# A change to a kernel

A Trainium2 kernel in raw Bass. Each change is traced through the code before it is run; then its result is given, and at the end why.

## The inputs

From the reference program:

~~~python
D_MODEL = 1024
BATCH = 1
SEQ = 256
DEPTH = 2
N_A_LAYERS = DEPTH // 2
N_B_LAYERS = DEPTH - N_A_LAYERS
N_DENSE = (DEPTH + 1) // 2
N_MOE = DEPTH // 2
CONV_K = 31
N_HEADS = 16
HEAD_DIM = D_MODEL // N_HEADS
MOBA_BLOCK = 256
MOBA_TOPK = 3
Q_CHUNK = 32
D_FF = ((8 * D_MODEL // 3 + 255) // 256) * 256
N_EXPERTS = 8
TOP_K_EXPERTS = 2
D_FF_EXPERT = 7 * D_MODEL // 2
ALPHA = (2.0 * DEPTH) ** 0.25
BETA = (8.0 * DEPTH) ** -0.25
LN_EPS = 1e-5
NEG_INF = -1e30
ADA_INIT = 0.5
DEPTH_2 = 1
CHUNK = 64
N_PREV_CHUNKS = 8
BAND = (N_PREV_CHUNKS + 1) * CHUNK
HEAD_DIM_2 = 64
N_HEADS_ATTN = 8
N_HEADS_RWKV = 8
D_ATTN = N_HEADS_ATTN * HEAD_DIM_2
D_RWKV = N_HEADS_RWKV * HEAD_DIM_2
REL_CLIP = 128
DECAY_LORA = 64
AAA_LORA = 64
MV_LORA = 32
GATE_LORA = 160
N_GROUPS = 4
EXPERTS_PER_GROUP = 8
N_EXPERTS_2 = N_GROUPS * EXPERTS_PER_GROUP
TOP_K_IN_GROUP = 2
D_EXPERT = 256
D_PLE = 256
DEEPNORM_ALPHA = (2 * DEPTH_2) ** 0.25
DEEPNORM_BETA = (8 * DEPTH_2) ** -0.25
Q0 = 0
def setup_inputs(seed=0):
    out = dict(first_inputs(seed))
    for name, value in second_inputs(seed + 1).items():
        if name != "x":
            out[name + "_2"] = value
    return out
def setup_inputs(seed=0):
    import zlib
    import numpy as np
    out = dict(_drawn_inputs(seed))
    spreads = {}
    factors = {'ada_b': 3.056,
     'conv_in_b': 4.486,
     'conv_dw_b': 4.397,
     'conv_norm_b': 5.362,
     'conv_out_b': 3.159,
     'kv_ada_b': 4.901,
     'router_b': 2.863,
     'rel_bias_2': 36.92,
     'decay_up_2': 7.658,
     'aaa_base_2': 6.919,
     'k_k_2': 54.183,
     'k_a_2': 8.0,
     'r_k_2': 3.43,
     'gn_g_2': 29.677,
     'gn_b_2': 38.956,
     'router_grp_bias_2': 8.0,
     'router_exp_bias_2': 21.713,
     'w_branch_attn_2': 2.682}
    for name, (base, spread) in spreads.items():
        noise = np.random.default_rng([zlib.crc32(name.encode()), seed]).standard_normal(out[name].shape)
        drawn = base * np.exp(spread * noise) if base else spread * noise
        out[name] = jnp.asarray(drawn.astype(out[name].dtype))
    for name, factor in factors.items():
        out[name] = (out[name] * factor).astype(out[name].dtype)
    return out
~~~

## The kernel

This version passes the check below. Parts that the changes do not touch are left out, as marked.

~~~python
import math
from contextlib import ExitStack
import concourse.bass as bass
from concourse import mybir
F32 = mybir.dt.float32
F32R = mybir.dt.float32r
I32 = mybir.dt.int32
ALU = mybir.AluOpType
ACT = mybir.ActivationFunctionType
AX = mybir.AxisListType.X
P = 128
UNIT = 2048
# ... lines 13 to 18 left out
class Tally:
# ... lines 20 to 22 left out
        self.banks, self.rot, self.occupant = {}, {}, {}
    def sem(self, name):
        if name not in self.sems:
            self.sems[name] = self.ctx.enter_context(self.nc.semaphore(name.replace(" ", "_")))
        return self.sems[name]
    def mark(self, label, sem, value):
        self.marks[label] = (sem, value)
    def at(self, label):
        if label not in self.marks and not self.known:
            return self.sem("stored"), 1
        sem, value = self.marks.get(label) or self.known[label]
        return self.sem(sem), value
class Engine:
    def __init__(self, tally, eng, name):
        self.t, self.eng, self.name = tally, eng, name
        self.stage = "start"
        self.last = None
    def tick(self, label=None):
        name = f"{self.name} {self.stage}"
        self.t.count[name] = self.t.count.get(name, 0) + 1
        self.last = (name, self.t.count[name])
        if label:
            self.t.mark(label, *self.last)
        return self.t.sem(name)
    def own(self):
        return self.t.sem(self.last[0]), self.last[1]
# ... lines 49 to 61 left out
    at, n = {}, 0
# ... lines 63 to 68 left out
        at[name] = n
        n += rows
    return at, n
def block_pair(nc, A, out, known):
    D, S = 1024, A["x"].shape[1]
    KT, TT = D // P, S // P
# ... lines 75 to 87 left out
    def add(key, w, c0, cols=256, kt=KT, split=True, r0=0):
        src = w[r0:r0 + kt * P, c0:c0 + cols].rearrange("(k p) n -> p k n", p=P)
        units.append((key, split, kt, cols, src))
# ... lines 91 to 101 left out
            add(("conv a", j), w, 256 * j)
        add(("conv g", j), w, D + 256 * j)
    ada(0, 2, 6)
    for j in range(4):
        add(("ada", 2, j), A["kv_ada_w"], 256 * j, split=False)
    for j in range(4):
        add(("conv_out", j), A["conv_out_w"][0], 256 * j)
    for j in range(4, 8):
        add(("ada", 2, j), A["kv_ada_w"], 256 * j, split=False)
    w13, w2 = A["ffn_w13"][0], A["ffn_w2"][0]
# ... lines 112 to 118 stand in the diff
    for j in range(NP):
        add(("ffn a", j), w13, 256 * j)
        add(("ffn b", j), w13, FF + 256 * j)
        if j:
            down(j - 1)
    down(NP - 1)
    ada(1, 1, 2)
    for j in range(4):
        add(("k", j), A["w_kv"], 256 * j)
    for j in range(4):
# ... lines 129 to 184 left out
    at_unit = {u[0]: n for n, u in enumerate(units)}
# ... lines 186 to 190 left out
    for u in units:
        split_before.append(split_before[-1] + u[1])
    with ExitStack() as ctx:
        T = Tally(nc, ctx, known)
        def sb(name, shape, dt=F32):
            return ctx.enter_context(nc.sbuf_tensor(name, shape, dt))
        raw_at = -(-nc.sbuf_base // 32) * 32
        ring_raw = sb("ring_raw", [P, RAW, UNIT])
        ring_hi = sb("ring_hi", [P, SPLIT, UNIT], F32R)
        ring_lo = sb("ring_lo", [P, SPLIT, UNIT], F32R)
        bank = [ctx.enter_context(nc.psum_tensor(f"bank{i}", [P, 512], F32)) for i in range(8)]
        xT = sb("xT", [P, KT, S])
        arena = nc.sbuf_base
        Hh, Hl = sb("Hh", [P, KT, S], F32R), sb("Hl", [P, KT, S], F32R)
        g_at = nc.sbuf_base
# ... lines 206 to 211 stand in the diff
        xg_hi = nc.alloc_sbuf_tensor_at("xg_hi", [P, 8, KT, P], F32R, offset=arena)
        xg_lo = nc.alloc_sbuf_tensor_at("xg_lo", [P, 8, KT, P], F32R, offset=arena + 4 * 8 * KT * P)
        cols = sb("cols", [P, KT, NROW])
        mods = sb("mods", [P, NV, KT])
        uT_at = nc.sbuf_base
        uT = sb("uT", [P, KT, PAD + S])
        psel = nc.alloc_sbuf_tensor_at("psel", [P, TT, 8 * P], F32R, offset=uT_at)
        gb = sb("gb", [P, KT])
        ident = sb("ident", [P, P])
# ... lines 221 to 224 left out
        stat = nc.alloc_sbuf_tensor_at("stat", [P, 2, S], F32, offset=mh_at)
        gg = nc.alloc_sbuf_tensor_at("gg", [P, 4, S], F32, offset=mh_at)[:, :, :]
# ... lines 227 to 235 left out
        before = sb("before", [P, P])
# ... lines 237 to 242 left out
        convd = nc.alloc_sbuf_tensor_at("convd", [P, KT, S], F32, offset=pselT_at)
        relb = nc.alloc_sbuf_tensor_at("relb", [P, HEADS2, S], F32, offset=pselT_at)
        held = {k: raw_at + 4 * UNIT * (at_unit[("w_out", k)] % RAW) for k in range(2)}
        XA2 = nc.alloc_sbuf_tensor_at("XA2", [P, HEADS2, 64], F32, offset=held[0])
        ZV2 = nc.alloc_sbuf_tensor_at("ZV2", [P, 512], F32, offset=held[0] + 4096)
        ArbT2 = nc.alloc_sbuf_tensor_at("ArbT2", [P, HEADS2, P], F32, offset=held[1])
        ArkT2 = nc.alloc_sbuf_tensor_at("ArkT2", [P, HEADS2, P], F32, offset=held[1] + 4096)
# ... lines 250 to 268 left out
        def weights(n):
            key, split, kt, c, _ = units[n]
            if split:
                s = split_before[n] % SPLIT
                return view(ring_hi, s, kt, c), view(ring_lo, s, kt, c)
            return view(ring_raw, n % RAW, kt, c), None
# ... lines 275 to 278 left out
        def take(pe, job, group="A"):
            i = T.rot.get(group, 0)
            T.rot[group] = i + 1
            b = GROUPS[group][i % len(GROUPS[group])]
            if T.occupant.get(b):
                pe.eng.wait_ge(*T.at("ev " + T.occupant[b]))
            T.occupant[b] = job
            T.banks[job] = b
            return bank[b]
        def ps(job):
            return bank[T.known.get("bank", {}).get(job, 0)]
# ... lines 290 to 348 left out
        def split_hi(act, upto):
            while nxt["act"] <= min(upto, len(units) - 1):
# ... lines 351 to 354 left out
                key, split, kt, c, _ = units[n]
# ... lines 356 to 363 left out
        def split_lo(dve, upto):
            while nxt["dve"] <= min(upto, len(units) - 1):
# ... lines 366 to 369 left out
                key, split, kt, c, _ = units[n]
# ... lines 371 to 382 left out
        def attention(pe, name, heads, Q, K, V, between=None):
# ... lines 384 to 405 left out
            def values(j):
# ... lines 407 to 410 left out
                for n in range(2):
                    h = 2 * j + n
                    mm(b[half(h)[1], 0:S], V[:, 0, 64 * h:64 * h + 64], prT[:, h % 3, 0:2 * P], start=True, stop=False,
                       skip_group_check=True)
                for n in range(2):
                    h = 2 * j + n
                    mm(b[half(h)[1], P:S], V[:, 1, 64 * h:64 * h + 64], prT[:, h % 3, 2 * P:3 * P], start=False,
                       stop=True, skip_group_check=True).then_inc(pe.tick(f"mm {name} o {h}"), 1)
# ... lines 419 to 428 left out
        def lora_pe(pe):
            mm = nc.tensor.matmul
            blk = lambda w, j, i: w[:, (2 * j + i) * P:(2 * j + i + 1) * P]
# ... lines 432 to 442 left out
        def gate_lora_pe(pe):
            mm = nc.tensor.matmul
            blk = lambda w, j, i: w[:, (2 * j + i) * P:(2 * j + i + 1) * P]
# ... lines 446 to 457 left out
        def head_sums_pe(pe, name, tile, ready):
            pe.eng.wait_ge(*T.at("head mask"))
            pe.eng.wait_ge(*T.at(ready))
# ... lines 461 to 465 left out
        def rwkv_pe(pe):
# ... lines 467 to 485 left out
            def tok(a):
                cs = slice(a * P, (a + 1) * P)
# ... lines 488 to 490 left out
            def outer(a, name, l, rr):
                cs = slice(a * P, (a + 1) * P)
# ... lines 493 to 552 left out
            def state_p(c):
# ... lines 554 to 556 left out
                for h in range(HEADS2):
                    r, i, _ = of_head(h)
# ... lines 559 to 561 left out
            def state_u(c):
                b0, _ = by_chunk(c)
# ... lines 564 to 573 left out
            def state_s(c):
                b0, _ = by_chunk(c)
# ... lines 576 to 587 left out
            def y_v(a):
# ... lines 589 to 591 left out
                for h in range(HEADS2):
                    mm(out_block(a, h), Vtok[:, a, 64 * h:64 * h + 64], ArkT[a][:, h, :], start=h < 2, stop=False,
                       skip_group_check=True)
            def y_s(c):
                _, t64 = by_chunk(c)
                a = c // 2
                pe.eng.wait_ge(*T.at(f"S {c}"))
                for h in range(HEADS2):
                    r, i, _ = of_head(h)
                    o = ps_y[a][r, i * P + 64 * (c % 2):i * P + 64 * (c % 2) + 64]
                    mm(o, Sc[r, i, :], rt_[r, i, t64], start=False, stop=False,
                       skip_group_check=True).then_inc(pe.tick(f"mm ys {c}"), 1)
            def y_u(a):
# ... lines 605 to 607 left out
                for h in range(HEADS2):
                    last = mm(out_block(a, h), U[:, 64 * h:64 * h + 64], ArbT[a][:, h, :], start=False, stop=True,
                              skip_group_check=True)
# ... lines 611 to 671 left out
        def shift_act(act):
            run = nc.scalar.activation
            act.eng.wait_ge(*T.at("mix 7"))
            run(tB[0:64, 7, :], tB[0:64, 4, :], ACT.Tanh).then_inc(act.tick("tanh w"), 1)
            run(tB[:, 5:7, :], tB[:, 5:7, :], ACT.Sigmoid).then_inc(act.tick("sigmoid g"), 1)
# ... lines 677 to 713 left out
        def rwkv_act(act):
# ... lines 715 to 761 left out
            run(gate_b[:, 0:4, :], gate_raw, ACT.Copy).then_inc(act.tick("gate raw"), 1)
# ... lines 763 to 785 left out
            act.eng.wait_ge(*T.at("gate raw"))
            for j in range(2):
                s = slice(4 * j, 4 * j + 4)
                run(gate_b[:, s, :], gate_b[:, s, :], ACT.Sigmoid).then_inc(act.tick("gate b"), 1)
# ... lines 790 to 795 left out
            for j in range(2):
                act.eng.wait_ge(*T.at(f"y out {j}"))
                s = slice(2 * j, 2 * j + 2)
                run(Hl[:, s, :], yw[:, s, :], ACT.Copy).then_inc(act.tick(f"hi wb {2 * j}"), 1)
# ... lines 800 to 808 left out
        def decay_dve(dve):
# ... lines 810 to 816 left out
            for k in range(4):
                for c in range(4):
                    cs = slice(64 * c, 64 * c + 64)
                    nc.vector.tensor_tensor_scan(uF[:, 256 * k + 64 * c:256 * k + 64 * c + 64],
                                                          ones[:, 0:64], wide[:, k, cs], 0.0, ALU.mult, ALU.add).then_inc(dve.tick(), 1)
# ... lines 822 to 868 left out
        def rwkv_dve(dve):
# ... lines 870 to 957 left out
            def y_lo(j):
                s, l = slice(2 * j, 2 * j + 2), slice(4 + 2 * j, 6 + 2 * j)
                dve.eng.wait_ge(*T.at(f"hi wb {2 * j}"))
                tt(Hl[:, l, :], yw[:, s, :], Hl[:, s, :].bitcast(F32), ALU.subtract).then_inc(dve.tick(f"lo wb {j}"), 1)
# ... lines 962 to 987 left out
        def tok_parts(m, j):
            s = (split_before[m.first] + 2) % SPLIT
            both = [ring[:, s, :].rearrange("p (a d) -> p a d", a=TT) for ring in (ring_hi, ring_lo)]
# ... lines 991 to 1000 left out
        def moe_pe(pe, m, H, counted=None):
# ... lines 1002 to 1065 left out
            def up(n, what, o):
# ... lines 1067 to 1072 left out
                wh, wl = (by_k(w) for w in halves(i))
# ... lines 1074 to 1079 left out
            def turn(n):
# ... lines 1081 to 1086 left out
                last.then_inc(pe.tick(f"mm {nm} turn {n}"), 1)
            def down(n):
# ... lines 1089 to 1097 left out
                for h, c in order:
                    i = m.unit(n, 4 + h)
                    wh, wl = (w.rearrange("p (k n) -> p k n", n=D) for w in halves(i))
                    o, ns = bank[DOWN + c][:, :], slice(512 * c, 512 * c + 512)
                    for k in range(2):
# ... lines 1103 to 1106 left out
                        last = mm(o, mh_hi[:, 2 * h + k, :], wl[:, k, ns], start=False, stop=end,
                                  skip_group_check=True)
                    if c:
                        finish(last, i, f"{nm} down {n}")
                    elif n == m.N - 1 and h:
                        last.then_inc(pe.tick(f"{nm} down half"), 1)
# ... lines 1113 to 1186 left out
        def moe_act(act, m, ahead=None, shifted=None):
# ... lines 1188 to 1193 left out
            def silu(n):
# ... lines 1195 to 1197 left out
                run(gate_act[n % 2], bank[gate_bank(n)][:, :], ACT.Silu).then_inc(act.tick(f"{nm} silu {n}"), 1)
            def turned(n):
                eng.wait_ge(*T.at(f"mm {nm} turn {n}"))
                run(mh_hi, bank[TURN][:, :].rearrange("p (k s) -> p k s", k=4), ACT.Copy)\
                    .then_inc(act.tick(f"{nm} turned_hi {n}"), 1)
            def y_hi(g):
                for c in range(2):
                    eng.wait_ge(*T.at(f"{nm} down half" if g == m.NG - 1 and c == 0 else f"{nm} down {(g + 1) * m.per - 1}"))
# ... lines 1206 to 1215 left out
            for j in range(4):
                act.eng.wait_ge(*T.at(f"mm {nm} tok {j}"))
                dst, _, src = tok_parts(m, j)
# ... lines 1219 to 1262 left out
        def moe_dve(dve, m, z, counted=None):
# ... lines 1264 to 1322 left out
            both = lambda t: t.unsqueeze(1).to_broadcast([P, TT, E])
# ... lines 1324 to 1328 left out
            tt(cum, cb[:, 0:2 * E].rearrange("p (a e) -> p a e", a=TT), both(off), ALU.add).then_inc(dve.tick(), 1)
            dve.eng.wait_ge(*dve.own())
            stt(has, cum, SLOTS - 0.5, sel[:, :, 0:E], ALU.is_lt, ALU.mult).then_inc(dve.tick(), 1)
            tt(slot, cum, both(first_slot[nm][:, :]), ALU.add).then_inc(dve.tick(), 1)
# ... lines 1333 to 1341 left out
            for hf in range(2):
                cs = slice(512 * hf, 512 * hf + 512)
                for a in range(TT):
                    ts(psel[:, a, cs], slots[:, cs], rmax[:, a, 7:8], None, ALU.is_equal).then_inc(dve.tick(), 1)
# ... lines 1346 to 1402 left out
            def hidden(n):
                eng.wait_ge(*T.at(f"{nm} silu {n}"))
                eng.wait_ge(*T.at(f"{nm} up {n} 3"))
                if n >= 2:
                    eng.wait_ge(*T.at(f"mm {nm} turn {n - 2}"))
                g, src = n // m.per, bank[value_bank(n)]
                w = 512 if m.G == 1 else 256
                for e in range(512 // w):
                    cs = slice(e * w, (e + 1) * w)
# ... lines 1412 to 1519 left out
        def rest_dve(dve, m, z, again=None):
# ... lines 1521 to 1524 left out
            with when_full(dve, m):
# ... lines 1526 to 1553 left out
                for k in range(KT):
                    z(k, tC[:, k, :]).then_inc(R("dve"), 1)
# ... lines 1556 to 1576 left out
        def conv_dve(dve, blocks, done, count=None):
            left = [(k, i) for i in range(TAPS) for k in blocks if (k, i) not in done][:count]
            for k, i in left:
# ... lines 1580 to 1582 left out
                else:
                    dve.eng.wait_ge(*done[k, i - 1])
                    ins = nc.vector.scalar_tensor_tensor(tA[:, k, :], uT[:, k, i:i + S],
# ... lines 1586 to 1611 left out
        def softmax_exp(act, name, heads, dst, between=None):
# ... lines 1613 to 1678 left out
        def _(eng):
# ... lines 1680 to 1684 left out
            def load(n):
                _, _, kt, c, src = units[n]
# ... lines 1687 to 1715 left out
            def spread():
                sp.eng.wait_ge(*T.at("m1 done"))
                sp.eng.wait_ge(*T.at("rel ready"))
# ... lines 1719 to 1777 left out
        def _(eng):
# ... lines 1779 to 1848 left out
            eng.tensor_copy(rel[:, 0:P - 1], rel[:, P - 1:P].to_broadcast([HEADS2, P - 1])).then_inc(pool.tick("rel ready"), 1)
# ... lines 1850 to 1868 left out
        def _(eng):
            pe = Engine(T, eng, "pe")
            mm = nc.tensor.matmul
            def ready(n):
                if units[n][1]:
                    pe.eng.wait_ge(T.sem("hi_done"), split_before[n] + 1)
                    pe.eng.wait_ge(T.sem("lo_done"), split_before[n] + 1)
                else:
                    landed(pe, n)
            def unit_end(ins, n, job=None):
                ins.then_inc(T.sem("unit_done"), 1)
                if job:
                    T.mark("mm " + job, "unit_done", done_at(n))
            def columns(key, job, Xh, Xl, fresh=None, group="A"):
                n = at_unit[key]
                kt, c = units[n][2], units[n][3]
                jobs = [job] if c <= 2 * P else [f"{job}.{i}" for i in range(c // (2 * P))]
                banks = [take(pe, i, group) for i in jobs]
                ready(n)
                wh, wl = weights(n)
                for blk in range(c // P):
                    o = banks[blk // 2][:, (blk % 2) * S:(blk % 2 + 1) * S]
                    for k in range(kt):
                        if fresh and blk == 0:
                            pe.eng.wait_ge(*T.at(f"hi {fresh} {k // 2 if fresh == 'convo' else k}"))
                            pe.eng.wait_ge(*T.at(f"lo {fresh} {k if fresh == 'a1 o' else k // 2}"))
                        cs = slice(blk * P, (blk + 1) * P)
                        mm(o, wh[:, k, cs], Xh[:, k, :], start=(k == 0), stop=False)
                        mm(o, wh[:, k, cs], Xl[:, k, :], start=False, stop=False)
                        last = mm(o, wl[:, k, cs], Xh[:, k, :], start=False, stop=(k == kt - 1))
                unit_end(last, n)
                for i in jobs:
                    T.mark("mm " + i, "unit_done", n + 1)
            def columns_by_block(named, Xh, Xl, fresh):
                ns = [at_unit[key] for key, _ in named]
                banks = [take(pe, job) for _, job in named]
                for k in range(KT):
                    pe.eng.wait_ge(*T.at(f"hi {fresh} {k // 2 if fresh == 'convo' else k}"))
                    pe.eng.wait_ge(*T.at(f"lo {fresh} {k // 2}"))
                    for n, b, (_, job) in zip(ns, banks, named):
                        if k == 0:
                            ready(n)
                        wh, wl = weights(n)
                        for blk in range(2):
                            o, cs = b[:, blk * S:(blk + 1) * S], slice(blk * P, (blk + 1) * P)
                            mm(o, wh[:, k, cs], Xh[:, k, :], start=(k == 0 and blk == 0), stop=False,
                               skip_group_check=True)
                            mm(o, wh[:, k, cs], Xl[:, k, :], start=False, stop=False, skip_group_check=True)
                            last = mm(o, wl[:, k, cs], Xh[:, k, :], start=False, stop=(k == KT - 1),
# ... lines 1918 to 1923 stand in the diff
                ready(n)
                wh, wl = weights(n)
                kt, c = units[n][2], units[n][3]
                for t in range(TT):
                    o = b[:, t * c:(t + 1) * c]
                    ts = slice(t * P, (t + 1) * P)
                    for k in range(kt):
                        mm(o, Xh[:, k, ts], wh[:, k, :], start=(k == 0), stop=False)
                        mm(o, Xl[:, k, ts], wh[:, k, :], start=False, stop=False)
                        last = mm(o, Xh[:, k, ts], wl[:, k, :], start=False, stop=(k == kt - 1))
                unit_end(last, n, job)
            to_turn = []
            def adaptive(l, j, turned):
                n = at_unit[("ada", l, j)]
                if j % 2 == 0:
                    take(pe, f"ada {l} {j // 2}")
                b = bank[T.banks[f"ada {l} {j // 2}"]]
                ready(n)
                w, _ = weights(n)
                for k in range(KT):
                    q = 32 * (k % 4)
                    last = mm(b[q:q + 32, (j % 2) * 256:(j % 2) * 256 + 256], cpad[:, k, :], w[:, k, :],
                              start=(k < 4), stop=(k >= 4), skip_group_check=True)
                unit_end(last, n, f"ada {l} {j // 2}" if j % 2 else None)
# ... lines 1948 to 1951 left out
            def turn_row(turned):
# ... lines 1953 to 1958 left out
                last.then_inc(pe.tick(f"mm turn {l} {p}"), 1)
            def transposes(job, pairs, group="A"):
                b = take(pe, job, group)
# ... lines 1962 to 1964 left out
            def keep_busy(n, group="A"):
# ... lines 1966 to 1968 left out
                for _ in range(n):
                    mm(bank[b][:, 0:P], ident[:, :], means[:, :], start=True, stop=True)
            pe.keep_busy = keep_busy
            def ln_stats(name, z, before=0, behind=0, order=range(KT), between=None, summed=False):
# ... lines 1973 to 1975 left out
                b = take(pe, "ln " + name)
                if summed:
                    pe.eng.wait_ge(*T.at(f"sum {name} 2"))
# ... lines 1979 to 2022 left out
            def conv_a_0(b, blk, k0):
                wh, wl = weights(at_unit["conv a", 0])
                o, cs = b[:, blk * S:(blk + 1) * S], slice(blk * P, (blk + 1) * P)
# ... lines 2026 to 2048 left out
            for what, which in conv_order:
# ... lines 2050 to 2062 left out
                for tap in (i, i + 1):
# ... lines 2064 to 2066 left out
                    for r in range(2):
                        rows = slice(64 * r, 64 * r + 64)
                        at = rows if tap == i else slice(64 - 64 * r, 128 - 64 * r)
                        last = mm((dw if tap == i else dx)[at, 0:S], diag[k, tap][rows, :], uT[rows, k, tap:tap + S],
                                  start=(i == 0), stop=(tap + 2 > last_tap(k)), skip_group_check=True)
# ... lines 2072 to 2078 left out
            for j in range(4):
                if j:
                    columns(("conv_out", j), f"out0 {j}", Gh, Gl)
                else:
                    columns_by_block([(("conv_out", 0), "out0 0")], Gh, Gl, "convo")
                    b3 = take(pe, "turn kv", "B")
                    for _ in range(2):
# ... lines 2086 to 2089 left out
            pe.stage = "ffn"
            acc = []
            late = list(range(4))
            def turned(l, p):
                if p % 2 == 0:
                    take(pe, f"turn {l} {p // 2}", "C" if p == 10 else "A")
                return bank[T.banks[f"turn {l} {p // 2}"]][:, 4 * (p % 2):4 * (p % 2) + 4]
            def ffn_down(j):
                n = at_unit[("ffn2", j)]
                if j == 0:
                    acc.extend(take(pe, f"ffn acc {i}", "D") for i in range(4))
                pe.eng.wait_ge(*T.at(f"fh {j}"))
                pe.eng.wait_ge(*T.at(f"fl {j}"))
                ready(n)
                wh, wl = weights(n)
                for cb in range(KT):
                    cs = slice(cb * P, (cb + 1) * P)
                    o = acc[cb // 2][:, (cb % 2) * S:(cb % 2 + 1) * S]
                    for k in range(2):
                        g = 2 * (j % 4) + k
                        first = j == 0 and cb % 2 == 0 and k == 0
                        end = j == NP - 1 and k == 1
                        mm(o, wh[:, k, cs], Gh[:, g, :], start=first, stop=False, skip_group_check=True)
                        mm(o, wh[:, k, cs], Gl[:, g, :], start=False, stop=False, skip_group_check=True)
# ... lines 2114 to 2134 stand in the diff
            ln_stats("ln1", tA, between=lambda: adaptive(1, 6, None))
            adaptive(1, 7, None)
            turn_row(turned)
            turn_row(turned)
            keep_busy(8)
            pe.stage = "attn"
            columns_by_block([(("k", j), f"k {j}") for j in range(2)], Hh, Hl, "kv")
            for j in range(2, 4):
                columns(("k", j), f"k {j}", Hh, Hl)
            for j in range(4):
                rows_of(("v", j), f"v {j}", Hh, Hl)
            pe.eng.wait_ge(*T.at("Gh q"))
            pe.eng.wait_ge(*T.at("Gl q"))
            for j in range(4):
                columns(("q", j), f"q {j}", Gh, Gl)
# ... lines 2150 to 2154 left out
            attention(pe, "a1", HEADS, tD, tB, tC[:, :, :].rearrange("p (a k) t -> p a (k t)", a=TT), between)
            for j in range(4):
                columns(("wo", j), f"wo {j}", Hh, Hl, None if j else "a1 o")
# ... lines 2158 to 2169 left out
            columns_by_block([(("rw", j), f"rw {j}") for j in range(2)], Hh, Hl, "b2")
            for j in range(2, 8):
                columns(("rw", j), f"rw {j}", Hh, Hl)
            for j in range(2):
                rows_of(("v2", j), f"v2 {j}", Hh, Hl)
            lora_pe(pe)
            columns(("q2", 0), "q2 0", Hh, Hl)
            gate_lora_pe(pe)
            columns(("q2", 1), "q2 1", Hh, Hl)
            head_sums_pe(pe, "ss", norms, "k squared")
            for j in range(2):
                columns(("k2", j), f"k2 {j}", Hh, Hl)
            columns(("ga", 0), "ga 0", Hh, Hl)
            head_sums_pe(pe, "rk", wide, "r k")
            for j in range(1, 4):
                columns(("ga", j), f"ga {j}", Hh, Hl)
# ... lines 2186 to 2198 left out
            pe.eng.wait_ge(*T.at("Hl mix"))
# ... lines 2200 to 2208 left out
            def projected(i):
# ... lines 2210 to 2212 left out
                wh, wl = weights(n)
                for blk in (2 * i, 2 * i + 1):
                    o, cs = b[:, (blk % 2) * S:(blk % 2 + 1) * S], slice(blk * P, (blk + 1) * P)
# ... lines 2216 to 2239 left out
        def _(eng):
# ... lines 2241 to 2267 left out
            def row_out(l, p, ahead=2):
# ... lines 2269 to 2271 left out
                if n >= 3:
                    act.eng.wait_ge(*T.at("mm turn %d %d" % pairs[n - 3]))
# ... lines 2274 to 2277 left out
            run(cpad[:, :, 0], ps("ccol")[:, 0:KT], ACT.Silu).then_inc(act.tick("ev ccol"), 1)
# ... lines 2279 to 2336 left out
            for j in range(4):
                split_hi(act, at_unit[("conv g", j)] + 2)
                act.eng.wait_ge(*T.at(f"mm conv g {j}"))
                for b in range(2):
                    k = 2 * j + b
                    run(tC[:, k, :], ps(f"conv g {j}")[:, b * S:(b + 1) * S], ACT.Sigmoid,
                                 bias=col("conv_in_b", k, 1)).then_inc(act.tick(f"ev conv g {j}"), 1)
                T.mark(f"gate {j}", *act.last)
# ... lines 2345 to 2347 left out
            for j in range(4):
                act.eng.wait_ge(*T.at(f"normed conv {j}"))
                for k in (2 * j, 2 * j + 1):
                    run(tD[:, k, :], tA[:, k, :], ACT.Silu, bias=col("conv_norm_b", k),
# ... lines 2352 to 2358 left out
            def gated(l, v, key, job, bias=None):
                for j in range(4):
                    split_hi(act, at_unit[(key, j)] + 2)
                    if key == "wo" and j == 3:
# ... lines 2363 to 2365 left out
                    for b in range(2):
                        k = 2 * j + b
                        run(tB[:, k, :], ps(f"{job} {j}")[:, b * S:(b + 1) * S], ACT.Identity,
# ... lines 2369 to 2372 left out
            split_hi(act, at_unit[("ffn b", 0)])
            ln("ln0")
            affine_hi("ffnin", "ln0", Hh, range(0, 4))
            row_out(2, 2, 0)
            affine_hi("ffnin", "ln0", Hh, range(4, 6))
            row_out(2, 3, 0)
            affine_hi("ffnin", "ln0", Hh, range(6, KT))
            act.stage = "ffn"
            late = list(range(4))
# ... lines 2382 to 2400 stand in the diff
                                row_out(1, i // 2)
            split_hi(act, at_unit[("k", 1)])
            for i in range(4):
                act.eng.wait_ge(*T.at(f"ffn down {NP - 1}"))
                act.eng.wait_ge(*T.at("mods 0 5"))
                for b in range(2):
                    k = 2 * i + b
                    run(tB[:, k, :], ps(f"ffn acc {i}")[:, b * S:(b + 1) * S], ACT.Identity,
                                 scale=mod(0, 5, k)).then_inc(act.tick(f"ev ffn acc {i}"), 1)
                T.mark(f"gated ffn {i}", *act.last)
# ... lines 2411 to 2420 left out
            for j in range(4):
# ... lines 2422 to 2425 left out
                run(tB[:, 2 * j:2 * j + 2, :], ps(f"k {j}")[:, :].rearrange("p (k t) -> p k t", k=2),
                             ACT.Copy).then_inc(act.tick(f"ev k {j}"), 1)
                T.mark(f"a1 kT {j}", *act.last)
            V = tC[:, :, :].rearrange("p (a k) t -> p a (k t)", a=TT)
# ... lines 2430 to 2485 left out
            for key, dst, sc in (("q2", Q2, 0.125), ("k2", K2, 1.0)):
                for j in range(2):
                    split_hi(act, at_unit[(key, j)] + 2)
                    act.eng.wait_ge(*T.at(f"mm {key} {j}"))
                    run(dst[:, 2 * j:2 * j + 2, :],
                                 ps(f"{key} {j}")[:, :].rearrange("p (k t) -> p k t", k=2), ACT.Copy, scale=sc).then_inc(act.tick(f"ev {key} {j}"), 1)
# ... lines 2492 to 2562 left out
        def _(eng):
# ... lines 2564 to 2639 left out
            def sum_of_blocks(name, j):
                dve.eng.wait_ge(*dve.own())
                tt(tC[:, 0:2, :], tA[:, 0:2, :] if j == 1 else tC[:, 0:2, :], tA[:, 2 * j:2 * j + 2, :], ALU.add)\
                    .then_inc(dve.tick(f"sum {name} {j}"), 1)
            def residual(name, job, key, l=None):
                for j in range(4):
# ... lines 2646 to 2650 left out
                    for k in (2 * j, 2 * j + 1):
                        stt(tA[:, k, :], xT[:, k, :], ALPHA, tB[:, k, :], ALU.mult, ALU.add).then_inc(dve.tick(f"z {name} {k}"), 1)
# ... lines 2653 to 2663 left out
            def biased(job, vectors):
                for i, (l, v) in enumerate(vectors):
                    dve.eng.wait_ge(*T.at(f"mm turn {l} {2 * v + 1}"))
                for i, (l, v) in enumerate(vectors):
                    row = ROW["ada_b"] + VEC(l, v) if l < 2 else ROW["kv_ada_b"] + v
                    tt(mods[:, VEC(l, v), :], ps(job)[:, 8 * i:8 * i + 8], cols[:, :, row], ALU.add)\
                        .then_inc(dve.tick("ev " + job), 1)
                for l, v in vectors:
                    T.mark(f"mods {l} {v}", *dve.last)
            def first_half(h):
                for v in range(2):
                    dve.eng.wait_ge(*T.at(f"mm turn 0 {2 * v + h}"))
                for v in range(2):
                    s = slice(4 * h, 4 * h + 4)
                    tt(mods[:, VEC(0, v), s], ps(f"turn first {h}")[:, 4 * v:4 * v + 4],
                       cols[:, s, ROW["ada_b"] + VEC(0, v)], ALU.add).then_inc(dve.tick(f"ev turn first {h}"), 1)
# ... lines 2680 to 2682 left out
            for j in range(4):
# ... lines 2684 to 2690 left out
                s = slice(2 * j, 2 * j + 2)
                dve.eng.wait_ge(*T.at(f"hi conv {2 * j + 1}"))
                dve.eng.wait_ge(*dve.own())
                tt(Hl[:, s, :], tD[:, s, :], Hh[:, s, :].bitcast(F32), ALU.subtract).then_inc(dve.tick(f"lo conv {j}"), 1)
                if j == 1:
                    split_lo(dve, at_unit[("conv a", 0)])
            T.mark("Hl conv", *dve.last)
            done = {}
            for j in range(4):
                split_lo(dve, at_unit[("conv g", j)] + 2)
                dve.eng.wait_ge(*T.at(f"mm conv a {j}"))
                dve.eng.wait_ge(*T.at(f"gate {j}"))
                dve.eng.wait_ge(*T.at("u padded"))
                for b in range(2):
                    k = 2 * j + b
                    stt(uT[:, k, PAD:PAD + S], ps(f"conv a {j}")[:, b * S:(b + 1) * S],
                                 col("conv_in_b", k), tC[:, k, :], ALU.add, ALU.mult).then_inc(dve.tick(f"ev conv a {j}"), 1)
# ... lines 2708 to 2714 left out
            def in_conv_norm():
                split_lo(dve, at_unit[("conv_out", 0)])
                biased("turn rest", [(0, v) for v in range(2, 6)])
            ln("conv", None, in_conv_norm)
            halves_lo("convo", Gl, tD, Gh)
            split_lo(dve, at_unit[("conv_out", 1)])
            T.mark("Gl conv", *dve.last)
            dve.eng.wait_ge(*T.at("mods 0 2"))
            tt(gb[:, :], cols[:, :, ROW["conv_out_b"]], mods[:, VEC(0, 2), :], ALU.mult).then_inc(dve.tick("gb"), 1)
            fold_in("ffnin")
            residual("ln0", "out0", "conv_out")
            ln("ln0", None, lambda: split_lo(dve, at_unit[("ffn b", 0)]), ("ffnin", tD, Hl, Hh))
            T.mark("Hl ffn", *dve.last)
            biased("turn kv", [(2, 0), (2, 1)])
            affine("ln_g", "ln_b", 0)
            dve.stage = "ffn"
            for j in range(NP + 1):
                if j < NP:
# ... lines 2733 to 2746 stand in the diff
                                ALU.subtract).then_inc(dve.tick(f"fl {j}"), 1)
            split_lo(dve, at_unit[("k", 1)])
            fold_in("kv")
            residual("ln1", "ffn", None)
            ln("ln1", low=("kv", tD, Hl, Hh))
            dve.stage = "attn"
            T.mark("Hl kv", *dve.last)
            biased("turn 1 1", [(1, 1)])
            dve.eng.wait_ge(*dve.own())
            fold_in("q")
            dve.eng.wait_ge(*dve.own())
            split_lo(dve, at_unit[("k", 2)])
            affine_lo("q", tB, Gl, Gh, range(0, 3))
            split_lo(dve, at_unit[("k", 3)])
            affine_lo("q", tB, Gl, Gh, range(3, 4))
# ... lines 2762 to 2764 left out
            for key in ("k", "v", "q"):
                for j in range(4):
                    split_lo(dve, at_unit[(key, j)] + (2 if key == "q" and j == 3 else 2))
            def between(i):
                if i >= 5 and (i - 5) % 4 == 0 and i <= 13:
                    v = 2 + (i - 5) // 4
                    biased(f"turn 1 {v}", [(1, v)])
                if i == 18:
                    split_lo(dve, at_unit[("wo", 0)])
            softmax_rest(dve, "a1", HEADS, lambda h, c0, w: (alibi[:, c0:c0 + w], 2.0 ** (-8.0 * (h + 1) / HEADS)), Hl, Hh, between)
            T.mark("Hl wo", *dve.last)
# ... lines 2776 to 2792 left out
            moe_dve(dve, m1, z_of_m1, lambda: biased("turn 1 5", [(1, 5)]))
# ... lines 2794 to 2796 left out
            ln("ln4", low=("b2", xT, Hl, Hh))
            T.mark("Hl b2", *dve.last)
# ... lines 2799 to 2801 left out
            for j in range(8):
# ... lines 2803 to 2810 left out
                for i in range(w):
                    blk = 2 * j + i
# ... lines 2813 to 2848 left out
            dve.eng.wait_ge(*T.at("gate a"))
# ... lines 2850 to 2857 left out
            dve.eng.wait_ge(*T.at("gate b"))
            for j in range(2):
                split_lo(dve, at_unit[("wb", j)] + 2)
                for i in range(2):
# ... lines 2862 to 2866 left out
                    tt(tC[:, k:k + 2, :], tC[:, k:k + 2, :], MA[:, k:k + 2, :], ALU.add).then_inc(dve.tick(f"f mix {2 * j + i}"), 1)
# ... lines 2868 to 2894 left out
            for j in range(4):
                split_lo(dve, at_unit[("pg", j)] + 2)
                dve.eng.wait_ge(*T.at(f"gate p {j}"))
# ... lines 2898 to 2902 left out
                for k in (2 * j, 2 * j + 1):
                    stt(tA[:, k, :], xT[:, k, :], ALPHA2, tB[:, k, :], ALU.mult, ALU.add).then_inc(dve.tick(f"z ln7 {k}"), 1)
# ... lines 2905 to 2915 left out
def kernel(**inputs):
# ... lines 2917 to 2928 left out
    _, known = program({})
    nc, _ = program(known)
    r = _run(nc, [arrays], core_ids=[0])
    return r.results[0]["out_0"]
~~~

## The check

Each version is built for the chip and then run in the instruction-level simulator with its race detector on. The run must end, and the outputs must be finite and agree with the reference within bounds. A version can fail by a data race, a semaphore race, a deadlock, NaN or inf, wrong values, a read of memory that it has not written, or a refusal by the build. The simulator fills memory that was never written with NaN and refuses most reads of bytes that still belong to an earlier tile.

## Change 1, to the kernel above

~~~diff
--- before.py
+++ after.py
@@ -112,7 +112,7 @@
     late = [("ada", 1, j) for j in range(4)]
     def down(j):
         add(("ffn2", j), w2, 0, D, 2, r0=256 * j)
-        for _ in range(3):
+        for _ in range(4):
             if late:
                 key = late.pop(0)
                 add(key, A["ada_w"][1], 256 * key[2], split=False)
@@ -206,6 +206,7 @@
         Gh, Gl = sb("Gh", [P, KT, S], F32R), sb("Gl", [P, KT, S], F32R)
         GhF = nc.alloc_sbuf_tensor_at("GhF", [P, KT, S], F32, offset=g_at)
         GlF = nc.alloc_sbuf_tensor_at("GlF", [P, KT, S], F32, offset=g_at + 4 * KT * S)
+        Hboth = nc.alloc_sbuf_tensor_at("Hboth", [P, 2, KT, S], F32R, offset=arena)
         HhF = nc.alloc_sbuf_tensor_at("HhF", [P, KT, S], F32, offset=arena)
         HlF = nc.alloc_sbuf_tensor_at("HlF", [P, KT, S], F32, offset=arena + 4 * KT * S)
         tA, tB, tD, scr, tC = (sb(n, [P, KT, S]) for n in ("tA", "tB", "tD", "scr", "tC"))
@@ -1918,6 +1919,21 @@
                                       skip_group_check=True)
                         if k == KT - 1:
                             unit_end(last, n, job)
+            def stacked(key, job):
+                n = at_unit[key]
+                banks = [take(pe, f"{job}.{blk}") for blk in range(2)]
+                ready(n)
+                wh, wl = weights(n)
+                for blk in range(2):
+                    o, cs = banks[blk], slice(blk * P, (blk + 1) * P)
+                    both = o[:, :].rearrange("p (i t) -> p i t", i=2)
+                    for k in range(KT):
+                        mm(both, wh[:, k, cs], Hboth[:, :, k, :], start=(k == 0), stop=False, skip_group_check=True)
+                        last = mm(o[:, 0:S], wl[:, k, cs], Hh[:, k, :], start=False, stop=(k == KT - 1),
+                                  skip_group_check=True)
+                    if blk == 0:
+                        last.then_inc(pe.tick(f"mm {job}.0"), 1)
+                unit_end(last, n, f"{job}.1")
             def rows_of(key, job, Xh, Xl):
                 n = at_unit[key]
                 b = take(pe, job)
@@ -2114,21 +2130,23 @@
                         last = mm(o, wl[:, k, cs], Gh[:, g, :], start=False, stop=end, skip_group_check=True)
                 unit_end(last, n)
                 T.mark(f"ffn down {j}", "unit_done", n + 1)
-                for _ in range(3):
+                for _ in range(4):
                     if late:
                         adaptive(1, late.pop(0), turned)
                         if not late:
                             turn_row(turned)
             for j in range(NP):
                 if j:
-                    columns(("ffn a", j), f"ffn a {j}", Hh, Hl)
+                    stacked(("ffn a", j), f"ffn a {j}")
                 else:
                     columns_by_block([(("ffn a", 0), "ffn a 0")], Hh, Hl, "ffnin")
                     for _ in range(2):
                         turn_row(lambda l, p: b3[:, 4 * p:4 * p + 4])
-                columns(("ffn b", j), f"ffn b {j}", Hh, Hl)
                 if j:
+                    stacked(("ffn b", j), f"ffn b {j}")
                     ffn_down(j - 1)
+                else:
+                    columns(("ffn b", j), f"ffn b {j}", Hh, Hl)
             ffn_down(NP - 1)
             adaptive(1, 4, None)
             adaptive(1, 5, None)
@@ -2382,19 +2400,22 @@
             for j in range(NP + 1):
                 if j < NP:
                     split_hi(act, at_unit[("ffn b", j)] + 2)
-                    act.eng.wait_ge(*T.at(f"mm ffn a {j}"))
-                    if j >= 4:
-                        act.eng.wait_ge(*T.at(f"fh {j - 4}"))
-                        act.eng.wait_ge(*T.at(f"fl {j - 4}"))
-                    run(tB[:, 2 * (j % 4):2 * (j % 4) + 2, :],
-                                 ps(f"ffn a {j}")[:, :].rearrange("p (k t) -> p k t", k=2), ACT.Silu).then_inc(act.tick(f"ev ffn a {j}"), 1)
+                    g = 2 * (j % 4)
+                    if j:
+                        act.eng.wait_ge(*T.at(f"sum ffn a {j}"))
+                        run(tB[:, g:g + 2, :], tB[:, g:g + 2, :], ACT.Silu).then_inc(act.tick(f"gate ffn {j}"), 1)
+                    else:
+                        act.eng.wait_ge(*T.at(f"mm ffn a {j}"))
+                        run(tB[:, g:g + 2, :], ps(f"ffn a {j}")[:, :].rearrange("p (k t) -> p k t", k=2), ACT.Silu)\
+                            .then_inc(act.tick(f"ev ffn a {j}"), 1)
+                        T.mark(f"gate ffn {j}", *act.last)
                     act.eng.wait_ge(*T.at(f"f ffn {j}"))
                     if j >= 4:
                         act.eng.wait_ge(*T.at(f"ffn down {j - 4}"))
                     g = 2 * (j % 4)
                     run(Gh[:, g:g + 2, :], tC[:, g:g + 2, :], ACT.Copy).then_inc(act.tick(f"fh {j}"), 1)
                 if j:
-                    for _ in range(3):
+                    for _ in range(4):
                         if late:
                             i = late.pop(0)
                             if i % 2:
@@ -2733,14 +2754,28 @@
                     split_lo(dve, at_unit[("ffn b", j)] + 2)
                     if j == 3:
                         biased("turn 1 0", [(1, 0)])
-                    dve.eng.wait_ge(*T.at(f"mm ffn b {j}"))
-                    dve.eng.wait_ge(*T.at(f"ev ffn a {j}"))
-                    if j >= 4:
-                        dve.eng.wait_ge(*T.at(f"fh {j - 4}"))
-                        dve.eng.wait_ge(*T.at(f"ffn down {j - 4}"))
                     g = 2 * (j % 4)
-                    tt(tC[:, g:g + 2, :], tB[:, g:g + 2, :],
-                                ps(f"ffn b {j}")[:, :].rearrange("p (k t) -> p k t", k=2), ALU.mult).then_inc(dve.tick(f"ev ffn b {j}"), 1)
+                    def sums(job, dst):
+                        for i in range(2):
+                            b = ps(f"{job}.{i}")
+                            dve.eng.wait_ge(*T.at(f"mm {job}.{i}"))
+                            nc.vector.tensor_copy(dst[:, g + i, :], b[:, 0:S]).then_inc(dve.tick(), 1)
+                            dve.eng.wait_ge(*dve.own())
+                            tt(dst[:, g + i, :], dst[:, g + i, :], b[:, S:2 * S], ALU.add)\
+                                .then_inc(dve.tick(f"ev {job}.{i}"), 1)
+                            T.mark(f"sum {job}", *dve.last)
+                    if j:
+                        sums(f"ffn a {j}", tB)
+                        sums(f"ffn b {j}", tC)
+                        dve.eng.wait_ge(*T.at(f"gate ffn {j}"))
+                        dve.eng.wait_ge(*dve.own())
+                        tt(tC[:, g:g + 2, :], tB[:, g:g + 2, :], tC[:, g:g + 2, :], ALU.mult).then_inc(dve.tick(), 1)
+                    else:
+                        dve.eng.wait_ge(*T.at(f"mm ffn b {j}"))
+                        dve.eng.wait_ge(*T.at(f"gate ffn {j}"))
+                        tt(tC[:, g:g + 2, :], tB[:, g:g + 2, :],
+                           ps(f"ffn b {j}")[:, :].rearrange("p (k t) -> p k t", k=2), ALU.mult)\
+                            .then_inc(dve.tick(f"ev ffn b {j}"), 1)
                     T.mark(f"f ffn {j}", *dve.last)
                     dve.eng.wait_ge(*T.at(f"fh {j}"))
                     tt(Gl[:, g:g + 2, :], tC[:, g:g + 2, :], Gh[:, g:g + 2, :].bitcast(F32),
~~~

### Trace

1. The diff, hunk by hunk.
 - Units: `down(j)` now inserts up to 4 `("ada", 1, j)` units, was 3. With `late` of 4, all sit after `ffn2 0`.
 - SBUF: `Hboth`, an F32R alias [P, 2, KT, S] at `arena`, over Hh and Hl.
 - PE: `stacked` takes two banks per unit, jobs `X.0` and `X.1`, with 512-column matmuls.
 - PE: `ffn_down` calls up to 4 `adaptive`, then `turn_row(turned)`. For j >= 1 `ffn a` and `ffn b` use `stacked`.
 - ACT: for j >= 1 it waits `sum ffn a j` and applies Silu in place on tB, label `gate ffn j`. Up to 4 row items follow per trip.
 - DVE: `sums` copies half 0 of each bank, adds half 1, and ticks `ev ffn a j.i` and `ev ffn b j.i`. It then multiplies into tC.

2. Sizes. D_FF = ((8192//3 + 255)//256)*256 = 2816, so 11 blocks of 256. S = 256, KT = 8, TT = 2.

3. Is `Hboth` Hh followed by Hl? Hh is [P, 8, 256], 4 bytes an element, 8192 bytes per partition, and Hl is allocated next. `HlF` is placed at `arena + 4 * KT * S`, the same address. `Hboth[:, :, k, :]` is [P, 2, 256] with dim 0 as partitions, so the operand is legal. Nothing is allocated.

4. Is the stacked arithmetic right? `mm(both, wh, Hboth...)` gives wh*Hh in columns 0..255 and wh*Hl in 256..511, 512 fp32 in all, exactly one bank. `start=(k == 0)` clears the bank's bits and writes all columns. `mm(o[:, 0:S], wl, Hh)` adds with start False. The Trainium skill's PSUM page limits one matmul to one bank and adds where the bit is set; both hold. Half 0 plus half 1 is the three-term product. The stop flag never covers half 1, but that page says `last_mm` has no observable effect, and group checks are skipped.

5. Are the DVE reads legal? `tensor_copy` has one PSUM input, and `tt(dst, dst, b[:, S:2*S])` has one SBUF and one PSUM input. The copy is followed by `dve.eng.wait_ge(*dve.own())`. Each bank is complete at `mm {job}.{i}`: `.0` ticks on the last matmul of blk 0, `.1` on the unit's end.

6. Overwriting tB group g at j >= 4: the old ACT write waited `fh` and `fl` of j - 4. The new DVE write is on DVE itself. Its earlier reader of tB, the multiply of trip j - 4, preceded `fh j-4`, for which DVE waited before `fl j-4`. For tC, the removed `fh j-4` wait is likewise covered by DVE's wait in that earlier trip; `fl j-4` also read tC on DVE. Its completion precedes later own waits, for instance the one inside `sums` for `ffn a`, before tC is written. Gl at j >= 4: DVE waits `fh j`, and ACT waits `ffn down {j-4}` before it. Covered.

7. Bank supply. `take` rotates over `GROUPS[group]` and waits `"ev " + T.occupant[b]`. The contents of GROUPS are left out, but a bound follows. `ffn_down(0)` takes four accumulators from D, which stay live until ACT's `ev ffn acc` after the loop. Group A is rotated by two takes per trip in the passing code over the remaining trips; if it held an accumulator bank, PE would wait there for ever. So A has at most 8 - 4 = 4 banks.

8. PE's takes from A, trip by trip, with 4 banks named 0..3 from `ffn a 0`:
 - j = 0: `ffn a 0` -> 0, `ffn b 0` -> 1.
 - j = 1: a1.0 -> 2, a1.1 -> 3, b1.0 -> 0 (waits `ev ffn a 0`, ACT), b1.1 -> 1 (waits `ev ffn b 0`, DVE). Both arrive.
 - `ffn_down(0)`: `late` is [0, 1, 2, 3] and all four are popped. `ada 1 0` -> 2 waits `ev ffn a 1.0`, `ada 1 1` -> 3 waits `ev ffn a 1.1`; DVE supplies both in trip 1.
 - `late` is empty, so `turn_row(turned)` runs here. `turned(1, 0)` executes `take(pe, "turn 1 0", "A")`, since p = 0 is not 10: bank 0, waits `ev ffn b 1.0`, which arrives.

9. Can the turn finish? ACT's trip 1 handles four late items and runs `row_out(1, 0)` and `row_out(1, 1)` after `fh 1`. That needs `f ffn 1`, finished adaptive matmuls and `mm turn` of earlier rows. Lines inside `adaptive` and `turn_row` are left out, but (1, 0) is turned in this call or earlier in the same `ffn_down(0)`.

10. Trip j = 2 on PE: a2.0 -> 1 (`ev ffn b 1.1`), a2.1 -> 2 (`ev ada 1 0`), b2.0 -> 3 (`ev ada 1 1`), b2.1 -> 0, whose occupant is `turn 1 0`. `take` therefore waits `ev turn 1 0`.

11. Who ticks `ev turn 1 0`? `biased("turn 1 0", [(1, 0)])` ticks `"ev " + job`, and on DVE it stands under `if j == 3:`. DVE reaches it only after trip 2, which contains `sums("ffn b 2", tC)`, waiting `mm ffn b 2.0` and `mm ffn b 2.1`. `stacked` takes both banks before any matmul of the unit: `banks = [take(...) for blk in range(2)]`. So neither mark is produced. PE waits for DVE's trip 3, and DVE waits in trip 2 for PE.

12. Does rotation phase or group size rescue it? After `turn 1 0`, the next A takes are a2.0, a2.1, b2.0, b2.1, exactly four. Any A of up to 4 banks returns to that bank no later than b2.1. An extra take between them would only hasten the return. Phase is irrelevant.

13. Why did the old order escape? The fourth adaptive and the turn came in `ffn_down(1)`, after trip 2's takes. The following takes belonged to trip 3, and `biased` runs at DVE's trip 3 before that trip's wait on `mm ffn b 3`. Moving the turn one trip earlier while leaving `if j == 3`, with four takes per trip, closes the cycle.

14. Weighing. Aliasing, arithmetic and buffer reuse close. The wait cycle at b2.1 does not depend on timing: PE holds at `ev turn 1 0`, DVE at `mm ffn b 2.0`, and ACT follows at `f ffn 2`. The forecast is a deadlock in the feed-forward loop at j = 2.

Verdict before the run: it deadlocks (chance of passing: 4 in 100).

### Result

The version read memory that it had not written, or went out of bounds.

~~~text
RuntimeError: Attempt to read data for sbuf tensor Hboth_51 (id: 16) accessed memory that's potentially conflicting with
  - Hh (line 196, 
~~~

## Trying a fix

The message, cut after Hh (line 196, refuses a read through Hboth of bytes belonging to Hh; line 196 is the allocation inside `sb`. `affine_hi("ffnin", ...)` writes Hh and `ln("ln0", ...)` receives Hl. At j = 1, `stacked` reads them through `Hboth[:, :, k, :]`, whose new `alloc_sbuf_tensor_at` line is the fault. Step 3's matching addresses do not transfer ownership. A repair must give writers and stacked readers one tensor. Making Hboth the allocation and Hh and Hl its slices covers every writer at once, including left-out ones; redirecting only FFN calls would need more edits. Steps 8 to 11 also hold: at j = 2 PE waits for `ev turn 1 0` before `b2.1`, while DVE supplies it only at j = 3. That evacuation must precede trip 2's sums.

~~~diff
--- before.py
+++ after.py
@@ -202,10 +202,10 @@
         xT = sb("xT", [P, KT, S])
         arena = nc.sbuf_base
-        Hh, Hl = sb("Hh", [P, KT, S], F32R), sb("Hl", [P, KT, S], F32R)
+        Hboth = sb("Hboth", [P, 2, KT, S], F32R)
+        Hh, Hl = Hboth[:, 0, :, :], Hboth[:, 1, :, :]
         g_at = nc.sbuf_base
         Gh, Gl = sb("Gh", [P, KT, S], F32R), sb("Gl", [P, KT, S], F32R)
         GhF = nc.alloc_sbuf_tensor_at("GhF", [P, KT, S], F32, offset=g_at)
         GlF = nc.alloc_sbuf_tensor_at("GlF", [P, KT, S], F32, offset=g_at + 4 * KT * S)
-        Hboth = nc.alloc_sbuf_tensor_at("Hboth", [P, 2, KT, S], F32R, offset=arena)
         HhF = nc.alloc_sbuf_tensor_at("HhF", [P, KT, S], F32, offset=arena)
         HlF = nc.alloc_sbuf_tensor_at("HlF", [P, KT, S], F32, offset=arena + 4 * KT * S)
@@ -2753,5 +2753,5 @@
                 if j < NP:
                     split_lo(dve, at_unit[("ffn b", j)] + 2)
-                    if j == 3:
+                    if j == 2:
                         biased("turn 1 0", [(1, 0)])
                     g = 2 * (j % 4)
~~~

Writes through Hh or Hl now belong to Hboth, so the stacked read has the right owner. The allocation still spans 16384 bytes per partition, so `arena` and `g_at` stay put. DVE evacuates `turn 1 0` before trip 2's sums; its turns need only trip 1 and `ffn_down(0)`, so the cycle opens. The risks are a left-out use of Hh or Hl that needs a tensor rather than a slice, and a hidden ring wait. A pass is more likely than not. Chance of passing: 77 in 100.

The patched version passed the check.

The run confirms that the two hunks together pass; neither was tested alone, nor on a chip. For the read, only the owner changes: addresses and waits stay as they were, so that hunk satisfies the simulator's check without changing which bytes the matmuls read. Moving `biased` changes DVE's order; every stacked matmul stays. "Steps 8 to 11 also hold" and "its turns need only trip 1 and `ffn_down(0)`" rest partly on left-out lines of `adaptive` and `turn_row`.

## Why change 1 failed

The deciding rule comes from the check's statement: most reads of bytes still held by another tensor are refused, even at the right address. Before the change the matmuls read `Hh` and `Hl` by the names under which they were written.

On a chip this read would likely find the right data (not run). The layout is identical, and trip 0's `columns_by_block(..., "ffnin")` already waits on every `hi` and `lo` mark before trip 1.

The trace in hindsight. Step 3 went wrong. It asked "is `Hboth` Hh followed by Hl?", matched the addresses, and closed with "Nothing is allocated". It never asked under which name the bytes were written before the read. The `alloc_sbuf_tensor_at` line and the writes naming `Hh` and `Hl` showed it. Step 14 repeated the error with "Aliasing, arithmetic and buffer reuse close", so the verdict named a deadlock where the run stopped at a refused read.

The wait cycle of steps 10 to 12 is likely real, but it comes in trip 2, after the refused read in trip 1; no run showed it. The patched version moves `biased("turn 1 0", ...)` to `j == 2`, ahead of `sums`, so it does not have that cycle.

Step 8 fixed the take of `turn 1 0` at the final `turn_row`, and step 13 placed the old version's take in `ffn_down(1)` in the same way. The printed lines settle neither, since `adaptive` may turn a row earlier. Step 12's bound survives: an extra take in between only brings the return sooner.

To carry over. When a change adds an overlapping SBUF tensor at a fixed offset, check that the bytes were last written under that tensor's own name before each read through it; for most reads a matching address and layout does not satisfy this simulator.
